# A change to a kernel

A Trainium2 kernel in raw Bass. Each change is traced through the code before it is run; then its result is given, and at the end why.

## The inputs

From the reference program:

~~~python
D_MODEL = 2048
BATCH = 1
SEQ = 256
DEPTH = 1
MIX_WIDTH = D_MODEL
POOL_WIDTH = MIX_WIDTH // 2
POOL_WINDOWS = (2, 4, 8, 16)
POOL_GROUP = POOL_WIDTH // len(POOL_WINDOWS)
FOX_WIDTH = MIX_WIDTH - POOL_WIDTH
FOX_HEADS = 8
FOX_HEAD_DIM = FOX_WIDTH // FOX_HEADS
Q_BLOCK = 128
IN_COLS = POOL_WIDTH + 3 * FOX_WIDTH + FOX_HEADS
N_MEM = 256
XATTN_HEADS = 4
XATTN_HEAD_DIM = D_MODEL // XATTN_HEADS
PEER_HEADS = 8
PEER_KEYS = 128
PEER_EXPERTS = PEER_KEYS * PEER_KEYS
PEER_QUERY_DIM = 256
PEER_HALF = PEER_QUERY_DIM // 2
PEER_TOPK = 16
PEER_TOKEN_CHUNK = 128
EPS = 1e-6
kernel_name = "hymba_pool_fox_peer_layer"
_drawn_inputs = setup_inputs
def setup_inputs(seed: int = 0) -> dict:
    key = jax.random.key(seed)
    ks = jax.random.split(key, 24)
    n = jax.random.normal
    D = D_MODEL
    f32 = jnp.float32
    return {
        "x": n(ks[0], (BATCH, SEQ, D), f32),
        "mem": n(ks[1], (BATCH, N_MEM, D), f32),
        "mix_norm": 1.0 + 0.05 * n(ks[2], (DEPTH, D), f32),
        "w_in": n(ks[3], (DEPTH, D, IN_COLS), f32) * D ** -0.5,
        "b_forget": 3.0 + 0.1 * n(ks[4], (DEPTH, FOX_HEADS), f32),
        "pool_w": n(ks[5], (DEPTH, len(POOL_WINDOWS), POOL_GROUP, POOL_GROUP), f32) * POOL_GROUP ** -0.5,
        "pool_scale": 1.0 + 0.1 * n(ks[6], (DEPTH, POOL_WIDTH), f32),
        "w_out": n(ks[7], (DEPTH, MIX_WIDTH, D), f32) * MIX_WIDTH ** -0.5,
        "xattn_norm": 1.0 + 0.05 * n(ks[8], (DEPTH, D), f32),
        "mem_norm": 1.0 + 0.05 * n(ks[9], (DEPTH, D), f32),
        "xattn_wq": n(ks[10], (DEPTH, D, D), f32) * D ** -0.5,
        "xattn_wk": n(ks[11], (DEPTH, D, D), f32) * D ** -0.5,
        "xattn_wv": n(ks[12], (DEPTH, D, D), f32) * D ** -0.5,
        "xattn_wo": n(ks[13], (DEPTH, D, D), f32) * D ** -0.5,
        "peer_norm": 1.0 + 0.05 * n(ks[14], (DEPTH, D), f32),
        "peer_wq": n(ks[15], (DEPTH, D, PEER_HEADS * PEER_QUERY_DIM), f32) * D ** -0.5,
        "peer_sub_keys": n(ks[16], (DEPTH, PEER_HEADS, 2, PEER_KEYS, PEER_HALF), f32) * PEER_HALF ** -0.5,
        "peer_u": n(ks[17], (DEPTH, PEER_EXPERTS, D), f32) * D ** -0.5,
        "peer_v": n(ks[18], (DEPTH, PEER_EXPERTS, D), f32) * 0.3,
        "final_norm": 1.0 + 0.05 * n(ks[19], (D,), f32),
    }
def setup_inputs(seed=0):
    import zlib
    import numpy as np
    out = dict(_drawn_inputs(seed))
    spreads = {}
    factors = {'b_forget': 24.424, 'xattn_norm': 5.683, 'mem_norm': 4.429, 'peer_norm': 6.705}
    for name, (base, spread) in spreads.items():
        noise = np.random.default_rng([zlib.crc32(name.encode()), seed]).standard_normal(out[name].shape)
        drawn = base * np.exp(spread * noise) if base else spread * noise
        out[name] = __import__('jax').numpy.asarray(drawn.astype(out[name].dtype))
    for name, factor in factors.items():
        out[name] = (out[name] * factor).astype(out[name].dtype)
    return out
~~~

## The kernel

This version passes the check below. Parts that the changes do not touch are left out, as marked.

~~~python
import concourse.bass as bass
from concourse import mybir
from contextlib import ExitStack
class Steps:
    def __init__(self, engine, semaphore, passed=None):
        self.engine, self.semaphore, self.passed, self.n = engine, semaphore, passed, 0
    def __call__(self, instruction, apart=False):
        instruction.then_inc(self.semaphore, 1)
        self.n, self.steps = self.n + 1, self.steps + 1
        self.engine.wait_ge(self.semaphore, self.n)
        if apart:
            self.engine.sem_inc(self.passed, 1)
    steps = 0
    def enter(self, i, per_turn):
        self.start, self.steps, self.per_turn = self.n, 0, per_turn
        self.n = i * per_turn + self.start
    def leave(self, turns):
        assert self.steps == self.per_turn, (self.steps, self.per_turn)
        self.n = self.start + turns * self.per_turn
# ... lines 20 to 23 left out
):
    F32, F32R, BF16, U32 = mybir.dt.float32, mybir.dt.float32r, mybir.dt.bfloat16, mybir.dt.uint32
    ALU, ACT, AX = mybir.AluOpType, mybir.ActivationFunctionType, mybir.AxisListType
    P = 128
    S, D = x.shape[1], x.shape[2]
    TT = S // P
    KT = D // P
    PW = pool_scale.shape[1]
    FH = b_forget.shape[1]
# ... lines 33 to 38 left out
    PH = peer_sub_keys.shape[1]
    KEYS = peer_sub_keys.shape[3]
    TOP = 16
    EPS = 1e-6
    LOW, MASKED = -3.0e38, -1.0e30
    assert TT == 2 and FD == P and XT == 4 and KEYS == P and S == mem.shape[1]
    CW, KC = 512, 2
    CH = KT // KC
# ... lines 47 to 50 left out
    ITEMS = {}
    at = 0
    for name, cols in (("in", PW + 3 * (D - PW)), ("k", D), ("v", D), ("out", D), ("q", D), ("o", D), ("peer", D)):
# ... lines 54 to 57 left out
    GROUPS = TT * PH
    def rows(w):
        return w.rearrange("o (k p) n -> p (o k) n", p=P)
    base = 16512
    KB = 1024
    at_h, at_t1, at_t2 = base, base + 16 * KB, base + 48 * KB
    at_k, at_v, at_f = base + 80 * KB, base + 96 * KB, base + 120 * KB
    at_raw, at_split, at_small = base + 140 * KB, base + 156 * KB, base + 188 * KB
    small = [at_small]
    def put(name, shape, dt, offset=None):
        size = 4 if dt != BF16 else 2
        for n in shape[1:]:
            size *= n
        if offset is None:
            offset, small[0] = small[0], small[0] + (size + 31) // 32 * 32
        return nc.alloc_sbuf_tensor_at(name, shape, dt, offset=offset)
# ... lines 74 to 77 left out
    SLOTS = 3 * RING
# ... lines 79 to 99 left out
    scores = put("scores", [P, TT, PH * 2 * KEYS], F32, at_v)
    skT = put("skT", [P, PH * 2, KEYS], F32, at_v + 16 * KB)
    foxv = put("foxv", [P, TT, FH * P], F32, at_f)
    foxs = put("foxs", [P, FH, 3 * P], F32, at_f + 8 * KB)
    pad = 16
    winA = put("winA", [P, GT, pad + S], F32, at_f + 8 * KB)
    winB = put("winB", [P, GT, pad + S], F32, at_f + 8 * KB + 2304)
    fz, fa, fe, fones = (put(n, [FH, S], F32, at_f + (16 + k) * KB) for k, n in enumerate(("fz", "fa", "fe", "fones")))
    hs = put("hs", [P, 2, TT, CW], F32, at_f)
    qs = put("qs", [P, 2, XT, S], F32, at_f)
    xp = put("xp", [P, XH, TT, S], F32, at_f + 8 * KB)
    xpT = put("xpT", [P, 2, TT, S], F32, at_f)
# ... lines 112 to 119 stand in the diff
    ident = put("ident", [P, P], F32)
    mask = put("mask", [P, 2 * P], F32)
    zeros = put("zeros", [P, CW], BF16)
    junk = put("junk", [P, 2, CW], BF16)
# ... lines 124 to 126 left out
    G_MIX, G_MEM, G_X, G_PEER, G_POOL = 0, KT, 2 * KT, 3 * KT, 4 * KT
    bf = put("bf", [FH, 1], F32)
    warm = put("warm", [P, 1], F32)
# ... lines 130 to 133 left out
    xfac = put("xfac", [P, TT], F32)
    fmax = put("fmax", [P, FH, TT], F32)
    fneg = put("fneg", [P, FH, TT], F32)
# ... lines 137 to 142 stand in the diff
    xrec = put("xrec", [P, 2, TT], F32)
    cur = put("cur", [P, 2, KEYS], F32, at_f + 8 * KB)
    rest = put("rest", [P, 2, KEYS], F32, at_f + 9 * KB)
    top = put("top", [P, 2, TOP], F32)
    top_at = put("top_at", [P, 2, TOP], U32)
    cand = put("cand", [P, TOP, TOP], F32, at_f + 10 * KB)
    cand_rest = put("cand_rest", [P, TOP, TOP], F32, at_f + 11 * KB)
    best = put("best", [P, TOP], F32)
# ... lines 151 to 168 stand in the diff
    w_q_r, w_o_r, w_peer_r = rows(xattn_wq), rows(xattn_wo), rows(peer_wq)
    u_rows, v_rows = peer_u.rearrange("o n d -> (o n) d"), peer_v.rearrange("o n d -> (o n) d")
    with ExitStack() as ctx:
        acc = ctx.enter_context(nc.psum_tensor("acc", [P, 2, 2, CW], F32))
        misc = ctx.enter_context(nc.psum_tensor("misc", [P, 4, CW], F32))
        def sem(name):
            return ctx.enter_context(nc.semaphore(name))
        mem_landed, small_landed, pool_landed, gate_landed = sem("mem_landed"), sem("small_landed"), sem("pool_landed"), sem("gate_landed")
        sk_landed, pgain_landed, fgain_landed, out_landed = sem("sk_landed"), sem("pgain_landed"), sem("fgain_landed"), sem("out_landed")
        x_landed = [sem(f"x_landed{t}") for t in range(TT)]
        raw_landed = [sem(f"raw_landed{s}") for s in range(RING)]
        hi_done, lo_even, lo_odd, chunk_used = sem("hi_done"), sem("lo_even"), sem("lo_odd"), sem("chunk_used")
        acc_free, head_done, head_read = sem("acc_free"), sem("head_done"), sem("head_read")
        peer_landed, peer_used = [sem(f"peer_landed{s}") for s in range(SLOTS)], sem("peer_used")
        consts, gains_T, gains_ready, wf_hi_done, wf_ready = sem("consts"), sem("gains_T"), sem("gains_ready"), sem("wf_hi_done"), sem("wf_ready")
        inv_ready = sem("inv_ready")
        squares, var_ready, root_ready, rstd_ready = sem("squares"), sem("var_ready"), sem("root_ready"), sem("rstd_ready")
        normed_ready = [sem(f"normed_ready{t}") for t in range(TT)]
        tr_ready, tr_hi, tr_lo = sem("tr_ready"), sem("tr_hi"), sem("tr_lo")
        f_done, fa_ready, fl_ready, cum_ready = sem("f_done"), sem("fa_ready"), sem("fl_ready"), sem("cum_ready")
        diff_ready, poolT_done = sem("diff_ready"), sem("poolT_done")
        qk_done, qk_read, fneg_ready, fexp_done, fp_ready = sem("qk_done"), sem("qk_read"), sem("fneg_ready"), sem("fexp_done"), sem("fp_ready")
        pT_done, pT_copied, fo_done, fo_hi, fo_lo = sem("pT_done"), sem("pT_copied"), sem("fo_done"), sem("fo_hi"), sem("fo_lo")
        h_copied = sem("h_copied")
        xs_done, xneg_ready, xexp_done, xp_ready = sem("xs_done"), sem("xneg_ready"), sem("xexp_done"), sem("xp_ready")
        xpT_done, xpT_copied, xo_done, xo_hi, xo_lo = sem("xpT_done"), sem("xpT_copied"), sem("xo_done"), sem("xo_hi"), sem("xo_lo")
# ... lines 195 to 202 stand in the diff
        dve_step, act_step, pool_step, passed = sem("dve_step"), sem("act_step"), sem("pool_step"), sem("passed")
        x_squared, table_ready, zero_ready, v_added, y_scaled = sem("x_squared"), sem("table_ready"), sem("zero_ready"), sem("v_added"), sem("y_scaled")
        block = ctx.enter_context(nc.Block())
        def wait_apart(engine, semaphore, value):
            engine.wait_ge(semaphore, value)
            engine.sem_inc(passed, 1)
        HW = CW // 2
        WKC = KC * CW // HW
        FIRST = ITEMS["peer"][0]
        def head_chunk(slot, kt, col, width):
            at = kt * HW + col
            return slot[:, at // CW, at % CW:at % CW + width]
        def xo_bank(u):
# ... lines 216 to 225 stand in the diff
        def _(sp):
            def item(n, w, i, first=False, chunks=range(CH)):
                for j in chunks:
                    if not (first and j < RING):
                        sp.wait_ge((lo_even, lo_odd)[j % 2], n * HALF + (j // 2 - 1))
                    sp.dma_start(raw[:, j % RING, :, :],
                                 w[:, j * KC:(j + 1) * KC, bass.ts(i, CW)]).then_inc(raw_landed[j % RING], 16)
            for t in range(TT):
                sp.dma_start(h[:, t, :], x[0, t * P:(t + 1) * P, :]).then_inc(x_landed[t], 16)
# ... lines 235 to 251 left out
            for name, w in (("k", w_k_r), ("v", w_v_r), ("out", w_out_r), ("q", w_q_r)):
                n0, items = ITEMS[name]
                with sp.Fori(0, items) as i:
                    item(i + n0, w, i)
            n0, items = ITEMS["o"]
# ... lines 257 to 264 left out
            n0, items = ITEMS["peer"]
            for c in range(PC):
                i, j, u = c // CH, c % CH, c % SLOTS
                if c < RING:
                    sp.wait_ge((lo_even, lo_odd)[u % 2], n0 * HALF + (u // 2 - 1))
                elif c < SLOTS:
                    sp.wait_ge(chunk_used, n0 * CH - HALF + (u % RING + 1))
                else:
                    sp.wait_ge(peer_used, c - SLOTS + 1)
                if i == 0:
                    kt = j % HALF * WKC
                    sp.dma_start(praw[:, u, :, :].rearrange("p k (a c) -> p (k a) c", c=HW),
                                 w_peer_r[:, kt:kt + WKC, j // HALF * HW:(j // HALF + 1) * HW]).then_inc(peer_landed[u], 16)
                else:
# ... lines 279 to 284 stand in the diff
                    cols = slice(half * D // 2, (half + 1) * D // 2)
                    sp.dma_start(out[0, c * P:(c + 1) * P, cols], y_out[:, c, cols]).then_inc(out_landed, 16)
            sp.wait_ge(out_landed, 16 * 2 * TT)
        @block.gpsimd
        def _(pool):
            step = Steps(pool, pool_step)
            step(nc.gpsimd.memset(ident[:, :], 0.0))
            nc.gpsimd.affine_select(out=ident[:, :], in_=ident[:, :], compare_op=ALU.not_equal, fill=1.0,
                                    base=0, pattern=[[-1, P]], channel_multiplier=1).then_inc(consts, 1)
            def low_parts(n, half, chunks=None):
                for j in chunks or range(half * HALF, half * HALF + HALF, 2):
                    pool.wait_ge(hi_done, n * CH + (j + 1))
# ... lines 297 to 301 left out
            nc.gpsimd.affine_select(out=mask[:, P:2 * P], in_=mask[:, P:2 * P], compare_op=ALU.is_ge, fill=MASKED,
                                    base=0, pattern=[[-1, P]], channel_multiplier=1).then_inc(consts, 1)
            step(nc.gpsimd.memset(sel[:, :, :], 0.0))
            nc.gpsimd.affine_select(out=sel[:, :, :], in_=sel[:, :, :], compare_op=ALU.not_equal, fill=1.0,
                                    base=0, pattern=[[-1, FH], [0, P]], channel_multiplier=1).then_inc(consts, 1)
# ... lines 307 to 312 stand in the diff
                                allow_small_or_imprecise_dtypes=True))
            for g in range(len(WINDOWS) - 1, -1, -1):
                step(nc.gpsimd.tensor_scalar(inv[:, g, :], inv[:, 0, :], float(WINDOWS[g]), None, ALU.min))
            pool.sem_inc(inv_ready, 1)
            with pool.Fori(1, ITEMS["peer"][0] - 1) as n:
# ... lines 318 to 368 stand in the diff
                for j in chunks or range(half * HALF, half * HALF + HALF):
                    act.wait_ge(raw_landed[j % RING], n * (2 * 16) + 16 * (j // RING + 1))
                    if not first:
                        act.wait_ge(chunk_used, n * CH + (j - RING + 1))
                    nc.scalar.activation(w_hi[:, j % RING, :, :], raw[:, j % RING, :, :], ACT.Copy).then_inc(hi_done, 1)
            def square_sums(src, i, before, fresh=False):
                for t in range(TT):
                    if not fresh:
                        act.wait_ge(squares, before * TT + (t - 1))
                    nc.scalar.activation(junk[:, t, :], src(t), ACT.Square, accum_out=sq[:, t, bass.ds(i, 1)]).then_inc(squares, 1)
# ... lines 379 to 381 left out
            def pair_hi(pair, bank, hi, kt, gain):
                act.wait_ge(tr_ready, pair + 1)
                for kk in range(2):
                    ins = nc.scalar.activation(hi[:, bass.ds(kt + kk, 1), :], misc[:, bank, kk * S:(kk + 1) * S], ACT.Copy,
                                               scale=gains[:, bass.ds(kt + (gain + kk), 1)])
# ... lines 387 to 432 left out
            for g in range(len(WINDOWS)):
                act.wait_ge(poolT_done, g + 1)
                for dt in range(GT):
                    col = G_POOL + g * GT + dt
                    ins = nc.scalar.activation(t1_hi[:, g * GT + dt, :], misc[:, g, dt * S:(dt + 1) * S], ACT.Copy,
                                               scale=gains[:, col:col + 1])
                ins.then_inc(tr_hi, 1)
            for p in range(PAIRS):
                act.wait_ge(tr_ready, PAIR0["mem"] + p + 1)
                for kk in range(2):
                    ins = nc.scalar.activation(t2_hi[:, 2 * p + kk, :], misc[:, p % 4, kk * S:(kk + 1) * S], ACT.Copy,
                                               scale=gains[:, G_MEM + 2 * p + kk:G_MEM + 2 * p + kk + 1])
# ... lines 445 to 467 left out
            n0, items = ITEMS["v"]
# ... lines 469 to 474 left out
            def residual_items(name, hi, gain, pair0, squares0):
                n0, items = ITEMS[name]
# ... lines 477 to 485 left out
            def x_exps(i):
                q = i % 2
                for t in range(TT):
                    act.wait_ge(xneg_ready, i * TT + t + 1)
                    nc.scalar.activation(xp[:, i, t, :], misc[:, 2 * q + t, 0:S], ACT.Exp, bias=xneg[:, q, t:t + 1],
                                         scale=xfac[:, t:t + 1], accum_out=xsum[:, q, t:t + 1]).then_inc(xexp_done, 1)
            residual_items("out", t2_hi, G_X, PAIR0["h1"], 4)
            n0, items = ITEMS["q"]
# ... lines 494 to 502 left out
            for u in range(2 * XH):
                act.wait_ge(xo_done, u + 1)
                nc.scalar.activation(t1_hi[:, 2 * u:2 * u + 2, :], xo_bank(u).rearrange("p (a s) -> p a s", a=2),
                                     ACT.Copy).then_inc(xo_hi, 1)
            residual_items("o", t2f, G_PEER, PAIR0["h2"], 8)
            n0, items = ITEMS["peer"]
            turn_hi(PAIR0["h2"], ITEMS["o"][1] - 1, t2f, G_PEER)
            root(4)
            def gate_exp(g):
# ... lines 512 to 533 stand in the diff
                    if c or i >= 2:
                        act.wait_ge(y_squared, 4 * c + i - 1)
                    nc.scalar.activation(junk[:, i % 2, :], y_sum[:, c, i * CW:(i + 1) * CW], ACT.Square,
                                         accum_out=sq[:, c, i:i + 1]).then_inc(y_squared, 1)
                act.wait_ge(y_var, c + 1)
                nc.scalar.activation(rt[:, c:c + 1], ss[:, c:c + 1], ACT.Sqrt).then_inc(y_root, 1)
                act.wait_ge(y_rstd, c + 1)
                nc.scalar.activation(y_out[:, c, 0:D // 2], y_out[:, c, 0:D // 2], ACT.Copy, scale=rstd[:, c:c + 1]).then_inc(y_scaled, 1)
            def evacuate_queries(i):
                act.wait_ge(peer_used, i * CH + CH)
# ... lines 544 to 550 left out
            def peer_scores(b):
                at, width = score_batch(b)
# ... lines 553 to 561 left out
            at, width = score_batch(0)
            nc.scalar.activation(scores[:, 1, at:at + width], misc[:, 1, 0:width], ACT.Copy, scale=rstd[:, 1:2]).then_inc(second_scores, 1)
            gate_exp(0)
# ... lines 565 to 568 left out
            gate_exp(1)
            evacuate_queries(2)
            peer_scores(3)
# ... lines 572 to 590 stand in the diff
            step = Steps(dve, dve_step, passed=passed)
            def low_parts(n, half, chunks=None):
                for j in chunks or range(half * HALF + 1, half * HALF + HALF, 2):
                    dve.wait_ge(hi_done, n * CH + (j + 1))
                    nc.vector.tensor_tensor(w_lo[:, j % RING, :, :], raw[:, j % RING, :, :],
                                            w_hi[:, j % RING, :, :].bitcast(F32), ALU.subtract).then_inc(lo_odd, 1)
            def reciprocal_root(k, sums):
                if sums is not None:
                    dve.wait_ge(squares, sums)
                    step(nc.vector.tensor_reduce(ss[:, :], sq[:, :, :], AX.X, ALU.add))
                nc.vector.tensor_scalar(ss[:, :], ss[:, :], 1.0 / D, EPS, ALU.mult, ALU.add).then_inc(var_ready, 1)
# ... lines 602 to 631 left out
            for half in range(2):
                cols = slice(half * D // 2, (half + 1) * D // 2)
# ... lines 634 to 812 left out
            n0, items = ITEMS["q"]
# ... lines 814 to 843 left out
            n0, items = ITEMS["peer"]
# ... lines 845 to 847 left out
            at, width = score_batch(0)
# ... lines 849 to 851 left out
            def top16(rows):
# ... lines 853 to 858 left out
                    nc.vector.max_index(places[:, 0:8], maxima[:, 0:8], values)
                each(lambda values, left, maxima, places: nc.vector.match_replace(left, maxima[:, 0:8], values, LOW), True)
# ... lines 861 to 867 stand in the diff
                                             top[:, 1, :].unsqueeze(1).to_broadcast([P, TOP, TOP]), ALU.add), apart=True)
                top16([(cand[:, :, :].rearrange("p a b -> p (a b)"), cand_rest[:, :, :].rearrange("p a b -> p (a b)"), best, pos)])
                nc.vector.tensor_scalar(neg_best[:, :], best[:, 0:1], -1.0, None, ALU.mult).then_inc(nbest_ready, 1)
                nc.vector.tensor_scalar(ab[:, 0, :], pos[:, :], 4, None, ALU.logical_shift_right)
                step(nc.vector.tensor_scalar(ab[:, 1, :], pos[:, :], TOP - 1, None, ALU.bitwise_and))
                step(nc.vector.tensor_tensor(hot[:, :, :, :].rearrange("p a k i -> p (a k) i"),
                                             ab[:, :, :].rearrange("p a k -> p (a k)").unsqueeze(2).to_broadcast([P, 2 * TOP, TOP]),
# ... lines 875 to 893 stand in the diff
                    if not (first and k == 0):
# ... lines 895 to 924 stand in the diff
                step(nc.vector.tensor_tensor(y_out[:, c, 0:D // 2], y_sum[:, c, 0:D // 2], final_gain[:, 0:D // 2], ALU.mult))
                dve.wait_ge(y_squared, 4 * (c + 1))
                step(nc.vector.tensor_reduce(ss[:, c:c + 1], sq[:, c, :], AX.X, ALU.add))
                nc.vector.tensor_scalar(ss[:, c:c + 1], ss[:, c:c + 1], 1.0 / D, EPS, ALU.mult, ALU.add).then_inc(y_var, 1)
                dve.wait_ge(y_root, c + 1)
                nc.vector.reciprocal(rstd[:, c:c + 1], rt[:, c:c + 1]).then_inc(y_rstd, 1)
# ... lines 931 to 984 stand in the diff
            def chunk_ready(n, j):
                pe.wait_ge((lo_even, lo_odd)[j % 2], n * HALF + (j // 2 + 1))
            def products(n, q, hi, lo, turned, between={}, ready=None):
                pe.wait_ge(acc_free, n + 1)
                for j in range(CH):
# ... lines 990 to 993 left out
                    for kk in range(KC):
                        kt = j * KC + kk
                        first, last = kt == 0, kt == KT - 1
# ... lines 997 to 1051 left out
            for f in range(FH):
                for t in range(TT):
# ... lines 1054 to 1056 left out
                    keys = (t + 1) * P
# ... lines 1058 to 1168 left out
            def p_scores(b, ts=range(TT)):
# ... lines 1170 to 1179 left out
                for t in ts:
                    if b == 0:
                        pe.wait_ge(head_read, t + 1)
                    for c in cs:
                        at = (c - cs[0]) * KEYS
# ... lines 1185 to 1196 left out
            n0, items = ITEMS["peer"]
# ... lines 1198 to 1217 left out
            def query_item(i, between):
# ... lines 1219 to 1223 left out
                for j in range(CH):
                    c = i * CH + j
                    pe.wait_ge(peer_landed[c % SLOTS], 16 * (c // SLOTS + 1))
                    for kk in range(KC):
                        kt = j * KC + kk
                        for ct in range(CT):
                            ins = nc.tensor.matmul(acc[:, q, ct // 2, ct % 2 * S:(ct % 2 + 1) * S], praw[:, c % SLOTS, kk, ct * P:(ct + 1) * P],
                                                   t2f[:, kt, :], start=kt == 0 and ct % 2 == 0, stop=kt == KT - 1 and ct % 2 == 1,
                                                   skip_group_check=True)
                    ins.then_inc(peer_used, 1)
                    if j == between:
                        p_scores(i)
            query_item(1, 0)
            query_item(2, HALF - 1)
# ... lines 1238 to 1265 stand in the diff
def kernel(**inputs):
    import numpy as _np
# ... lines 1268 to 1282 left out
~~~

## The check

Each version is built for the chip and then run in the instruction-level simulator with its race detector on. The run must end, and the outputs must be finite and agree with the reference within bounds. A version can fail by a data race, a semaphore race, a deadlock, NaN or inf, wrong values, a read of memory that it has not written, or a refusal by the build. The simulator fills memory that was never written with NaN and refuses most reads of bytes that still belong to an earlier tile.

## Change 1, to the kernel above

~~~diff
--- before.py
+++ after.py
@@ -112,8 +112,20 @@
     skraw = put("skraw", [P, PH * 2, P], F32, at_f + 8 * KB)
     pq = put("pq", [P, 2, CT, S], F32, at_f)
     u_ring = put("u_ring", [P, 4, D], F32, at_t1)
-    v_ring = put("v_ring", [P, 4, D], F32, at_split)
-    final_gain = put("final_gain", [P, D], F32, at_raw)
+    DENSE = 40
+    FROM = KEYS - DENSE
+    WB = 8
+    BATCHES = P // WB
+    HS = TOP * PH
+    v_parts = (put("v_low", [P, 2, D], F32, at_t2 + 16 * KB), put("v_high", [P, 2, D], F32, at_split + 16 * KB),
+               put("v_more", [P, 2, D], F32, at_k))
+    VS = 4
+    V2S = 6
+    wT = (put("wT0", [P, DENSE, P], F32, at_raw), put("wT1", [P, DENSE, P], F32, at_v))
+    final_gain = put("final_gain", [P, D], F32, at_raw + 20 * KB)
+    hotB = put("hotB", [P, 2, WB, DENSE], F32, at_raw + 28 * KB)
+    listsT = put("listsT", [P, 3, P], F32, at_raw + 28 * KB + 2560)
+    hotA = put("hotA", [P, 2, WB, P], F32, at_f)
     product = put("product", [P, D], BF16, at_f + 16 * KB)
     y_sum = put("y_sum", [P, TT, D], F32, at_t2)
     y_out = put("y_out", [P, TT, D], F32, at_t2 + 16 * KB)
@@ -137,6 +149,7 @@
     fsum = put("fsum", [P, FH, TT], F32)
     frec = put("frec", [P, FH, TT], F32)
     pT = put("pT", [P, 2, 3 * P], F32)
+    lists = put("lists", [P, 3, TT, HS], F32, small[0] - 3 * KB)
     xmax = put("xmax", [P, 2, TT], F32)
     xneg = put("xneg", [P, 2, TT], F32)
     xsum = put("xsum", [P, 2, TT], F32)
@@ -151,18 +164,17 @@
     pos = put("pos", [P, TOP], U32)
     ab = put("ab", [P, 2, TOP], U32)
     hot = put("hot", [P, 2, TOP, TOP], F32, at_f + 12 * KB)
-    picked = put("picked", [P, 2, TOP], F32)
     iota = put("iota", [P, TOP], F32)
     neg_best = put("neg_best", [P, 1], F32)
     exps = put("exps", [P, TOP], F32)
     exp_sum = put("exp_sum", [P, 1], F32)
     exp_rec = put("exp_rec", [P, 1], F32)
     gate = put("gate", [P, 2, TOP], F32)
-    idx_u = put("idx_u", [P, 2, TOP], U32)
-    idx_v = put("idx_v", [P, 2, TOP], U32)
+    idx = put("idx", [P, GROUPS, TOP], U32)
+    low_wts = put("low_wts", [P, GROUPS, TOP], F32)
+    keys = put("keys", [P, KEYS], F32)
     dots = put("dots", [P, 2, TOP], F32)
     acts = put("acts", [P, 2, TOP], F32)
-    wts = put("wts", [P, 2, TOP], F32)
     diag = put("diag", [P, 4, P], F32, at_f + 14 * KB)
     assert small[0] <= 229344, small[0]
     w_in_r, w_k_r, w_v_r, w_out_r = rows(w_in), rows(xattn_wk), rows(xattn_wv), rows(w_out)
@@ -195,8 +207,11 @@
         skT_done, skT_copied, ps_done = sem("skT_done"), sem("skT_copied"), sem("ps_done")
         first_scores, second_scores, scores_ready = sem("first_scores"), sem("second_scores"), sem("scores_ready")
         u_landed = [sem(f"u_landed{s}") for s in range(4)]
-        v_landed = [sem(f"v_landed{s}") for s in range(4)]
-        routed, idx_v_ready, nbest_ready, gexp_done = sem("routed"), sem("idx_v_ready"), sem("nbest_ready"), sem("gexp_done")
+        v_landed = [sem(f"v_landed{s}") for s in range(VS)]
+        late_landed = [sem(f"late_landed{s}") for s in range(V2S)]
+        tile_landed = [sem(f"tile_landed{s}") for s in range(4)]
+        routed, nbest_ready, gexp_done = sem("routed"), sem("nbest_ready"), sem("gexp_done")
+        lists_done, hot_ready, wT_done, wT_copied, tile_used = sem("lists_done"), sem("hot_ready"), sem("wT_done"), sem("wT_copied"), sem("tile_used")
         dot_done, gelu_done, wts_ready, diag_ready, v_used = sem("dot_done"), sem("gelu_done"), sem("wts_ready"), sem("diag_ready"), sem("v_used")
         y_gained, y_rstd = sem("y_gained"), sem("y_rstd")
         y_done, y_added, y_squared, y_var, y_root, y_ready = sem("y_done"), sem("y_added"), sem("y_squared"), sem("y_var"), sem("y_root"), sem("y_ready")
@@ -216,10 +231,15 @@
             return acc[:, 1, u % 2, :] if u % 4 < 2 else misc[:, u % 4, :]
         PAIRS = KT // 2
         PAIR0 = {"x": 0, "mem": PAIRS, "h1": 2 * PAIRS, "h2": 3 * PAIRS}
-        BY_DVE = [2, 5, 8, 11, 12, 13, 14, 15]
-        BY_PE = [k for k in range(TOP) if k not in BY_DVE]
         PC = CH * ITEMS["peer"][1]
         AHEAD = 12
+        TILE0 = PH * TOP
+        def v_slot(i):
+            return v_parts[i // 2][:, i % 2, :]
+        def v_share(p):
+            if p < 2:
+                return range(0)
+            return range(8 * (p - 2), 8 * (p - 1)) if p < PH else range(48 + 10 * (p - PH), 58 + 10 * (p - PH))
         def score_batch(b):
             return (b * HW, HW) if b < 2 else ((b - 1) * CW, CW)
         @block.sync
@@ -279,6 +299,12 @@
                     sp.dma_start(praw[:, u, :, :], w_peer_r[:, j * KC:(j + 1) * KC, i * CW:(i + 1) * CW]).then_inc(peer_landed[u], 16)
             sp.wait_ge(scores_ready, items)
             sp.dma_start(final_gain[:, :], final_norm.rearrange("(o d) -> o d", o=1).to_broadcast([P, D])).then_inc(fgain_landed, 16)
+            for t in range(DENSE):
+                if t < 4:
+                    sp.wait_ge(dot_done, GROUPS * TOP - 4 + t + 1)
+                else:
+                    sp.wait_ge(tile_used, t - 3)
+                sp.dma_start(u_ring[:, t % 4, :], v_rows[(FROM + t) * KEYS:(FROM + t + 1) * KEYS, :]).then_inc(tile_landed[t % 4], 16)
             for c in range(TT):
                 for half in range(2):
                     sp.wait_ge((y_scaled, y_ready)[half], c + 1)
@@ -307,6 +333,8 @@
             low_parts(1, 0)
             nc.gpsimd.memset(zeros[:, :], 0.0).then_inc(consts, 1)
             nc.gpsimd.memset(fones[:, :], 1.0).then_inc(consts, 1)
+            nc.gpsimd.iota(keys[:, :], pattern=[[1, KEYS]], base=0, channel_multiplier=0,
+                           allow_small_or_imprecise_dtypes=True)
             nc.gpsimd.iota(iota[:, :], pattern=[[1, TOP]], base=0, channel_multiplier=0,
                            allow_small_or_imprecise_dtypes=True).then_inc(consts, 1)
             step(nc.gpsimd.iota(inv[:, 0, :], pattern=[[1, S]], base=1, channel_multiplier=0,
@@ -318,51 +346,41 @@
                 low_parts(n, 1)
                 low_parts(n + 1, 0)
             low_parts(ITEMS["peer"][0] - 1, 1)
-            def gather_u(p, q, k, fresh=False):
-                if not (fresh and k < 4):
-                    wait_apart(pool, dot_done, p * TOP + (k - 3))
+            def gather_u(p, k):
+                n = p * TOP + k
+                if n >= 4:
+                    pool.wait_ge(dot_done, n - 3)
                 nc.gpsimd.indirect_dma_start(
                     out=u_ring[:, k % 4, :], out_offset=None, in_=u_rows,
-                    in_offset=bass.IndirectOffsetOnAxis(ap=idx_u[:, q, k:k + 1], axis=0)).then_inc(u_landed[k % 4], 16)
-            def gather_v(g, q, k, fresh=False):
-                if not (fresh and k < 4):
-                    wait_apart(pool, v_used, g * TOP + (k - 3))
+                    in_offset=bass.IndirectOffsetOnAxis(ap=idx[:, p, k:k + 1], axis=0)).then_inc(u_landed[k % 4], 16)
+            def gather_v(n, slot, landed):
                 nc.gpsimd.indirect_dma_start(
-                    out=v_ring[:, k % 4, :], out_offset=None, in_=v_rows,
-                    in_offset=bass.IndirectOffsetOnAxis(ap=idx_v[:, q, k:k + 1], axis=0)).then_inc(v_landed[k % 4], 16)
-            def period(p, q):
-                pool.wait_ge(routed, p + 1)
-                pool.wait_ge(idx_v_ready, p)
-                for k in range(TOP):
-                    gather_u(p, q, k)
-                    gather_v(p - 1, 1 - q, k)
+                    out=v_slot(slot), out_offset=None, in_=v_rows,
+                    in_offset=bass.IndirectOffsetOnAxis(ap=idx[:, n // TOP, n % TOP:n % TOP + 1], axis=0),
+                    bounds_check=FROM * KEYS - 1, oob_is_err=False).then_inc(landed, 16)
             pool.wait_ge(routed, 1)
             pool.wait_ge(chunk_used, ITEMS["peer"][0] * CH)
             for k in range(TOP):
-                gather_u(0, 0, k, fresh=True)
-            pool.wait_ge(routed, 2)
-            for k in range(AHEAD):
-                gather_u(1, 1, k)
-            pool.wait_ge(idx_v_ready, 1)
-            pool.wait_ge(peer_used, PC)
-            for k in range(TOP):
-                gather_v(0, 0, k, fresh=True)
-                if k + AHEAD < TOP:
-                    gather_u(1, 1, k + AHEAD)
-            with pool.Fori(1, GROUPS // 2) as b:
-                period(b * 2, 0)
-                period(b * 2 + 1, 1)
-            pool.wait_ge(idx_v_ready, GROUPS)
-            for k in range(TOP):
-                if k - 4 in BY_DVE:
-                    pool.wait_ge(v_added, BY_DVE.index(k - 4) + 1)
-                elif k >= 4:
-                    pool.wait_ge(v_used, (GROUPS - 1) * TOP + BY_PE.index(k - 4) + 1)
+                gather_u(0, k)
+            for p in range(1, GROUPS):
+                pool.wait_ge(routed, p + 1)
+                share = v_share(p)
+                for k in range(TOP):
+                    gather_u(p, k)
+                    for n in share[k * len(share) // TOP:(k + 1) * len(share) // TOP]:
+                        if n >= VS:
+                            pool.wait_ge(v_used, n - VS + 1)
+                        elif n == 2:
+                            pool.wait_ge(peer_used, PC - CH)
+                        gather_v(n, n % VS, v_landed[n % VS])
+            for m in range(TILE0):
+                if m >= V2S:
+                    pool.wait_ge(v_added, m - V2S + 1)
+                elif m < VS:
+                    pool.wait_ge(v_used, TILE0 - VS + m + 1)
                 else:
-                    pool.wait_ge(v_used, (GROUPS - 1) * TOP + k - 3)
-                nc.gpsimd.indirect_dma_start(
-                    out=v_ring[:, k % 4, :], out_offset=None, in_=v_rows,
-                    in_offset=bass.IndirectOffsetOnAxis(ap=idx_v[:, 1, k:k + 1], axis=0)).then_inc(v_landed[k % 4], 16)
+                    pool.wait_ge(dot_done, GROUPS * TOP)
+                gather_v(TILE0 + m, m % V2S, late_landed[m % V2S])
         @block.scalar
         def _(act):
             def high_parts(n, half, first=False, chunks=None):
@@ -512,22 +530,34 @@
                 act.wait_ge(nbest_ready, g + 1)
                 nc.scalar.activation(exps[:, :], best[:, :], ACT.Exp, bias=neg_best[:, 0:1],
                                      accum_out=exp_sum[:, 0:1]).then_inc(gexp_done, 1)
-            def diagonals(g, q, ks=range(TOP), fresh=False):
-                act.wait_ge(wts_ready, g + 1)
-                for k in ks:
-                    if not fresh:
-                        act.wait_ge(v_used, g * TOP + (k - 3))
-                    nc.scalar.activation(diag[:, k % 4, :], ident[:, :], ACT.Copy, scale=wts[:, q, k:k + 1]).then_inc(diag_ready, 1)
+            def diagonals(ns):
+                for n in ns:
+                    act.wait_ge(wts_ready, n // TOP + 1)
+                    if n >= 4:
+                        act.wait_ge(v_used, n - 3)
+                    nc.scalar.activation(diag[:, n % 4, :], ident[:, :], ACT.Copy,
+                                         scale=low_wts[:, n // TOP, n % TOP:n % TOP + 1]).then_inc(diag_ready, 1)
+            def weights_T(b):
+                c, t = b // BATCHES, b % BATCHES * WB
+                act.wait_ge(wT_done, b + 1)
+                nc.scalar.activation(wT[c][:, :, t:t + WB], acc[:, 0, b % 2, 0:WB * DENSE].rearrange("p (t x) -> p x t", x=DENSE),
+                                     ACT.Copy).then_inc(wT_copied, 1)
             def gelu(g, q, c):
                 act.wait_ge(dot_done, g * TOP + TOP)
                 nc.scalar.activation(acts[:, q, :], dots[:, q, :], ACT.Gelu, scale=rstd[:, c:c + 1]).then_inc(gelu_done, 1)
-            def period(p, q, c, second=False, last=False):
-                if second:
-                    diagonals(p - 1, 1 - q, range(4), fresh=True)
-                if not last:
+            def period(p):
+                if p + 1 < GROUPS:
                     gate_exp(p + 1)
-                diagonals(p - 1, 1 - q, range(4 if second else 0, TOP))
-                gelu(p, q, c)
+                share = v_share(p)
+                diagonals(share[:4])
+                if p >= PH:
+                    weights_T(2 * (p - PH))
+                    diagonals(share[4:7])
+                    weights_T(2 * (p - PH) + 1)
+                    diagonals(share[7:])
+                else:
+                    diagonals(share[4:])
+                gelu(p, p % 2, p // PH)
             def finish(c):
                 for i in range(4):
                     act.wait_ge(y_added, 4 * c + i + 1)
@@ -572,19 +602,14 @@
             gelu(0, 0, 0)
             evacuate_queries(items - 1)
             peer_scores(items)
-            period(1, 1, 0, second=True)
-            for c in range(TT):
-                with act.Fori(c * PH // 2 + 1 - c, (c + 1) * PH // 2 - c) as b:
-                    period(b * 2, 0, c)
-                    period(b * 2 + 1, 1, c)
+            gate_exp(2)
+            gelu(1, 1, 0)
+            for p in range(2, GROUPS):
+                period(p)
+            nc.scalar.activation(warm[:, :], zeros[:, 0:1], ACT.Sqrt).then_inc(table_ready, 1)
+            for b in range(BATCHES, 2 * BATCHES):
+                weights_T(b)
             finish(0)
-            period(GROUPS - 2, 0, 1)
-            period(GROUPS - 1, 1, 1, last=True)
-            nc.scalar.activation(warm[:, :], zeros[:, 0:1], ACT.Sqrt).then_inc(table_ready, 1)
-            act.wait_ge(wts_ready, GROUPS)
-            for m, k in enumerate(BY_PE):
-                act.wait_ge(v_used, (GROUPS - 1) * TOP + m - 3)
-                nc.scalar.activation(diag[:, m % 4, :], ident[:, :], ACT.Copy, scale=wts[:, 1, k:k + 1]).then_inc(diag_ready, 1)
             finish(1)
         @block.vector
         def _(dve):
@@ -861,7 +886,7 @@
                 each(lambda values, left, maxima, places: nc.vector.max(maxima[:, 8:16], left), True)
                 each(lambda values, left, maxima, places: nc.vector.max_index(places[:, 8:16], maxima[:, 8:16], left), True)
             def route(g, q, c, head):
-                step(nc.vector.tensor_copy(cur[:, :, :], scores[:, c, bass.ds(head * (2 * KEYS), 2 * KEYS)].rearrange("p (a k) -> p a k", a=2)),
+                step(nc.vector.tensor_copy(cur[:, :, :], scores[:, c, head * (2 * KEYS):(head + 1) * (2 * KEYS)].rearrange("p (a k) -> p a k", a=2)),
                      apart=True)
                 top16([(cur[:, a, :], rest[:, a, :], top[:, a, :], top_at[:, a, :]) for a in range(2)])
                 step(nc.vector.tensor_tensor(cand[:, :, :], top[:, 0, :].unsqueeze(2).to_broadcast([P, TOP, TOP]),
@@ -875,19 +900,33 @@
                                              iota[:, :].unsqueeze(1).to_broadcast([P, 2 * TOP, TOP]), ALU.is_equal))
                 step(nc.vector.tensor_tensor(hot[:, :, :, :], hot[:, :, :, :],
                                              top_at[:, :, :].unsqueeze(2).to_broadcast([P, 2, TOP, TOP]), ALU.mult))
-                step(nc.vector.tensor_reduce(picked[:, :, :], hot[:, :, :, :], AX.X, ALU.add))
-                nc.vector.scalar_tensor_tensor(idx_u[:, q, :], picked[:, 0, :], float(KEYS), picked[:, 1, :],
+                at = slice(g % PH * TOP, (g % PH + 1) * TOP)
+                step(nc.vector.tensor_reduce(lists[:, 0:2, c, at], hot[:, :, :, :], AX.X, ALU.add))
+                nc.vector.scalar_tensor_tensor(idx[:, g, :], lists[:, 0, c, at], float(KEYS), lists[:, 1, c, at],
                                                ALU.mult, ALU.add).then_inc(routed, 1)
             def gates(g, q):
                 dve.wait_ge(gexp_done, g + 1)
                 step(nc.vector.reciprocal(exp_rec[:, :], exp_sum[:, :]))
                 step(nc.vector.tensor_scalar(gate[:, q, :], exps[:, :], exp_rec[:, 0:1], None, ALU.mult))
-            ROUTE_STEPS = 1 + 4 + 1 + 4 + 4 + 2
-            def weights(g, q, fresh=False):
+            def weights(g):
+                c, at = g // PH, slice(g % PH * TOP, (g % PH + 1) * TOP)
                 dve.wait_ge(gelu_done, g + 1)
-                if not fresh:
-                    dve.wait_ge(diag_ready, g * TOP - (TOP - 1))
-                nc.vector.tensor_tensor(wts[:, q, :], acts[:, q, :], gate[:, q, :], ALU.mult).then_inc(wts_ready, 1)
+                step(nc.vector.tensor_tensor(lists[:, 2, c, at], acts[:, g % 2, :], gate[:, g % 2, :], ALU.mult))
+                nc.vector.scalar_tensor_tensor(low_wts[:, g, :], lists[:, 0, c, at], float(FROM), lists[:, 2, c, at],
+                                               ALU.is_lt, ALU.mult).then_inc(wts_ready, 1)
+            def take_lists(c):
+                dve.wait_ge(lists_done, c + 1)
+                step(nc.vector.tensor_copy(listsT[:, :, :].rearrange("p a t -> p (a t)"), acc[:, 1, 0, 0:3 * P]))
+            def one_hots(b):
+                t, q = b % BATCHES * WB, b % 2
+                if b >= 2:
+                    dve.wait_ge(wT_done, b - 1)
+                nc.vector.tensor_tensor(hotA[:, q, :, :], listsT[:, 1, t:t + WB].unsqueeze(2).to_broadcast([P, WB, KEYS]),
+                                        keys[:, :].unsqueeze(1).to_broadcast([P, WB, KEYS]), ALU.is_equal)
+                step(nc.vector.tensor_tensor(hotB[:, q, :, :], listsT[:, 0, t:t + WB].unsqueeze(2).to_broadcast([P, WB, DENSE]),
+                                             keys[:, FROM:].unsqueeze(1).to_broadcast([P, WB, DENSE]), ALU.is_equal))
+                nc.vector.tensor_tensor(hotB[:, q, :, :], hotB[:, q, :, :], listsT[:, 2, t:t + WB].unsqueeze(2).to_broadcast([P, WB, DENSE]),
+                                        ALU.mult).then_inc(hot_ready, 1)
             def dot_products(g, q, c, ks, first=False):
                 for k in ks:
                     dve.wait_ge(u_landed[k % 4], g * (16 * TOP // 4) + 16 * (k // 4 + 1))
@@ -895,30 +934,38 @@
                         dve.wait_ge(dot_done, g * TOP + k)
                     nc.vector.tensor_tensor_reduce(out=product[:, :], in0=u_ring[:, k % 4, :], in1=hn[:, c, :], scale=1.0, scalar=0.0,
                                                    op0=ALU.mult, op1=ALU.add, accum_out=dots[:, q, k:k + 1]).then_inc(dot_done, 1)
-            def period(g, q, c, next_c, next_head, last=False):
-                for s in range(4):
-                    dve.wait_ge(v_landed[s], g * (16 * TOP // 4) - 16 * TOP // 4)
-                dve.wait_ge(routed, g + 1)
-                nc.vector.tensor_copy(idx_v[:, q, :], idx_u[:, q, :]).then_inc(idx_v_ready, 1)
-                weights(g - 1, 1 - q)
-                dve.wait_ge(wts_ready, g)
-                if not last:
-                    route(g + 1, 1 - q, next_c, next_head)
+            def period(g):
+                q, c = g % 2, g // PH
+                weights(g - 1)
+                if g + 1 < GROUPS:
+                    if g + 1 < PH:
+                        dve.wait_ge(scores_ready, (g + 1) // 2 + 1)
+                    route(g + 1, 1 - q, (g + 1) // PH, (g + 1) % PH)
                     gates(g + 1, 1 - q)
-                dot_products(g, q, c, range(0, TOP))
+                if g < PH:
+                    dot_products(g, q, c, range(0, TOP))
+                else:
+                    if g == PH:
+                        take_lists(0)
+                    dot_products(g, q, c, range(0, 6))
+                    one_hots(2 * (g - PH))
+                    dot_products(g, q, c, range(6, 12))
+                    one_hots(2 * (g - PH) + 1)
+                    dot_products(g, q, c, range(12, TOP))
+            def add_values(m):
+                dve.wait_ge(late_landed[m % V2S], 16 * (m // V2S + 1))
+                if m:
+                    dve.wait_ge(v_added, m)
+                nc.vector.scalar_tensor_tensor(y_sum[:, 1, :], v_slot(m % V2S), low_wts[:, PH + m // TOP, m % TOP:m % TOP + 1],
+                                               (y_sum if m else h)[:, 1, :], ALU.mult, ALU.add).then_inc(v_added, 1)
             def finish(c):
-                k = TOP - 1
-                if c == 0:
-                    dve.wait_ge(y_done, 1)
-                else:
-                    dve.wait_ge(v_landed[k % 4], GROUPS * (16 * TOP // 4))
+                dve.wait_ge(y_done, c + 1)
                 for i in range(4):
                     cols = slice(i * CW, (i + 1) * CW)
                     if c == 0:
                         ins = nc.vector.tensor_tensor(y_sum[:, c, cols], misc[:, i, :], h[:, c, cols], ALU.add)
                     else:
-                        ins = nc.vector.scalar_tensor_tensor(y_sum[:, c, cols], v_ring[:, k % 4, cols], wts[:, 1, k:k + 1],
-                                                             y_sum[:, c, cols], ALU.mult, ALU.add)
+                        ins = nc.vector.tensor_tensor(y_sum[:, c, cols], acc[:, i // 2, i % 2, :], y_sum[:, c, cols], ALU.add)
                     ins.then_inc(y_added, 1)
                 dve.wait_ge(fgain_landed, 16)
                 dve.wait_ge(y_added, 4 * c + 4)
@@ -931,54 +978,33 @@
                 dve.wait_ge(y_rstd, c + 1)
                 nc.vector.scalar_tensor_tensor(y_out[:, c, D // 2:D], y_sum[:, c, D // 2:D], rstd[:, c:c + 1], final_gain[:, D // 2:D],
                                                ALU.mult, ALU.mult).then_inc(y_ready, 1)
-            def two_periods(b, c, next_c, last=False):
-                head = b * 2 - c * PH
-                period(b * 2, 0, c, c, head + 1)
-                period(b * 2 + 1, 1, c, next_c, (head + 2) if next_c == c else 0, last=last)
             route(0, 0, 0, 0)
-            dve.wait_ge(routed, 1)
-            nc.vector.tensor_copy(idx_v[:, 0, :], idx_u[:, 0, :]).then_inc(idx_v_ready, 1)
             dot_products(0, 0, 0, range(0, 4), first=True)
             gates(0, 0)
             dot_products(0, 0, 0, range(4, 8))
             dve.wait_ge(scores_ready, 1)
             route(1, 1, 0, 1)
-            dve.wait_ge(routed, 2)
-            nc.vector.tensor_copy(idx_v[:, 1, :], idx_u[:, 1, :]).then_inc(idx_v_ready, 1)
             dot_products(0, 0, 0, range(8, TOP))
             gates(1, 1)
             dot_products(1, 1, 0, range(0, 8))
-            weights(0, 0, fresh=True)
-            dve.wait_ge(wts_ready, 1)
+            weights(0)
             dot_products(1, 1, 0, range(8, AHEAD))
             dve.wait_ge(scores_ready, 2)
             route(2, 0, 0, 2)
             gates(2, 0)
             dot_products(1, 1, 0, range(AHEAD, TOP))
-            dve.wait_ge(scores_ready, items)
-            HB = PH // 2
-            with dve.Fori(0, HB - 2) as i:
-                step.enter(i, 2 * ROUTE_STEPS)
-                two_periods(i + 1, 0, 0)
-            step.leave(HB - 2)
-            two_periods(HB - 1, 0, 1)
-            with dve.Fori(0, HB - 1) as i:
-                step.enter(i, 2 * ROUTE_STEPS)
-                two_periods(i + HB, 1, 1)
-            step.leave(HB - 1)
+            for g in range(2, GROUPS):
+                period(g)
+            weights(GROUPS - 1)
+            take_lists(1)
+            for b in range(BATCHES):
+                one_hots(BATCHES + b)
+                if b % 2:
+                    add_values(b // 2)
+            for m in range(BATCHES // 2, TILE0):
+                add_values(m)
+            dve.wait_ge(v_added, TILE0)
             finish(0)
-            two_periods(2 * HB - 1, 1, 1, last=True)
-            weights(GROUPS - 1, 1)
-            dve.wait_ge(wts_ready, GROUPS)
-            for m, k in enumerate(BY_DVE[:-1]):
-                dve.wait_ge(v_landed[k % 4], (GROUPS - 1) * (16 * TOP // 4) + 16 * (k // 4 + 1))
-                nc.vector.scalar_tensor_tensor(y_sum[:, 1, :], v_ring[:, k % 4, :], wts[:, 1, k:k + 1], (y_sum if m else h)[:, 1, :],
-                                               ALU.mult, ALU.add).then_inc(v_added, 1)
-                dve.wait_ge(v_added, m + 1)
-                if k == TOP - 5:
-                    dve.wait_ge(y_done, TT)
-                    step(nc.vector.tensor_tensor(y_sum[:, 1, :], acc[:, :, :, :].rearrange("p a b n -> p (a b n)"),
-                                                 y_sum[:, 1, :], ALU.add))
             finish(1)
         @block.tensor
         def _(pe):
@@ -1238,28 +1264,62 @@
             query_item(3, HALF - 1)
             p_scores(4)
             pe.wait_ge(scores_ready, items)
-            for c in range(TT):
-                banks = [misc[:, n, :] for n in range(4)] if c == 0 else [acc[:, n // 2, n % 2, :] for n in range(4)]
-                for o in banks:
-                    nc.tensor.matmul(o, zeros[:, 0:P], zeros[:, :], start=True, stop=False)
-                with pe.Fori(c * PH, (c + 1) * PH - c) as g:
-                    for k in range(TOP):
-                        pe.wait_ge(v_landed[k % 4], g * (16 * TOP // 4) + 16 * (k // 4 + 1))
-                        pe.wait_ge(diag_ready, g * TOP + (k + 1))
-                        for n, o in enumerate(banks):
-                            ins = nc.tensor.matmul(o, diag[:, k % 4, :], v_ring[:, k % 4, n * CW:(n + 1) * CW], start=False, stop=False)
-                        ins.then_inc(v_used, 1)
-                if c == TT - 1:
-                    g = GROUPS - 1
-                    for m, k in enumerate(BY_PE):
-                        pe.wait_ge(v_landed[k % 4], g * (16 * TOP // 4) + 16 * (k // 4 + 1))
-                        pe.wait_ge(diag_ready, g * TOP + m + 1)
-                        for n, o in enumerate(banks):
-                            ins = nc.tensor.matmul(o, diag[:, m % 4, :], v_ring[:, k % 4, n * CW:(n + 1) * CW], start=False, stop=False)
-                        ins.then_inc(v_used, 1)
-                for o in banks:
-                    ins = nc.tensor.matmul(o, zeros[:, 0:P], zeros[:, :], start=False, stop=True)
-                ins.then_inc(y_done, 1)
+            low = [misc[:, n, :] for n in range(4)]
+            high = [acc[:, n // 2, n % 2, :] for n in range(4)]
+            def take_values(n):
+                pe.wait_ge(v_landed[n % VS], 16 * (n // VS + 1))
+                pe.wait_ge(diag_ready, n + 1)
+                for i, o in enumerate(low):
+                    ins = nc.tensor.matmul(o, diag[:, n % 4, :], v_slot(n % VS)[:, i * CW:(i + 1) * CW], start=False, stop=False)
+                ins.then_inc(v_used, 1)
+            def turn_lists(c):
+                pe.wait_ge(wts_ready, (c + 1) * PH)
+                for a in range(3):
+                    ins = nc.tensor.transpose(acc[:, 1, 0, a * P:(a + 1) * P], lists[:, a, c, :], ident[:, :])
+                ins.then_inc(lists_done, 1)
+            def scatter_weights(b):
+                pe.wait_ge(hot_ready, b + 1)
+                if b >= 2:
+                    pe.wait_ge(wT_copied, b - 1)
+                for t in range(WB):
+                    ins = nc.tensor.matmul(acc[:, 0, b % 2, t * DENSE:(t + 1) * DENSE], hotA[:, b % 2, t, :], hotB[:, b % 2, t, :],
+                                           start=True, stop=True)
+                ins.then_inc(wT_done, 1)
+            def dense_tile(t, c):
+                for i, o in enumerate((low, high)[c]):
+                    ins = nc.tensor.matmul(o, wT[c][:, t, :], u_ring[:, t % 4, i * CW:(i + 1) * CW], start=c == 1 and t == 0, stop=t == DENSE - 1)
+                return ins
+            for o in low:
+                nc.tensor.matmul(o, zeros[:, 0:P], zeros[:, :], start=True, stop=False)
+            for p in range(2, GROUPS):
+                share = v_share(p)
+                for n in share[:4]:
+                    take_values(n)
+                if p >= PH:
+                    if p == PH:
+                        turn_lists(0)
+                    scatter_weights(2 * (p - PH))
+                    for n in share[4:7]:
+                        take_values(n)
+                    scatter_weights(2 * (p - PH) + 1)
+                    for n in share[7:]:
+                        take_values(n)
+                else:
+                    for n in share[4:]:
+                        take_values(n)
+            turn_lists(1)
+            for b in range(BATCHES, 2 * BATCHES):
+                scatter_weights(b)
+            pe.wait_ge(wT_copied, 2 * BATCHES)
+            for t in range(DENSE):
+                pe.wait_ge(tile_landed[t % 4], 16 * (t // 4 + 1))
+                ins = dense_tile(t, 0)
+                if t < DENSE - 4:
+                    dense_tile(t, 1).then_inc(tile_used, 1)
+            ins.then_inc(y_done, 1)
+            for t in range(DENSE - 4, DENSE):
+                ins = dense_tile(t, 1)
+            ins.then_inc(y_done, 1)
 _INS = ['x', 'mem', 'mix_norm', 'w_in', 'b_forget', 'pool_w', 'pool_scale', 'w_out', 'xattn_norm', 'mem_norm', 'xattn_wq',
         'xattn_wk', 'xattn_wv', 'xattn_wo', 'peer_norm', 'peer_wq', 'peer_sub_keys', 'peer_u', 'peer_v', 'final_norm']
 _OUTS = [((1, 256, 2048), 'float32')]
~~~

### Trace

1. Hunks in order.
 - Buffers: `v_ring` gives way to `v_parts` (six slots in three places). New are `wT`, `hotA`, `hotB`, `listsT`, and `lists` over `pT`. `final_gain` moves.
 - Small buffers: `picked`, `idx_u`, `idx_v`, `wts` go; `idx`, `low_wts`, `keys` come.
 - Semaphores: `idx_v_ready` goes; `late_landed`, `tile_landed`, `lists_done`, `hot_ready`, `wT_done`, `wT_copied`, `tile_used` come.
 - Sync: 40 dense tiles of `v_rows` go into `u_ring`.
 - Pool: an iota for `keys`; unrolled gathers with `v_share` and a bounds check.
 - Scalar: `diagonals`, `weights_T`, an unrolled `period`.
 - Vector: lists, one-hots, `add_values`, an unrolled `period`.
 - Tensor: `take_values`, `turn_lists`, `scatter_weights`, `dense_tile`.

2. Space. In KB from `base`: `wT0` takes 140 to 160 (40*128*4 = 20 KB), `final_gain` 160 to 168, `hotB` 2560 B, and `listsT` 1536 B ends at 172. `v_high` takes 172 to 188. Nothing overlaps. `lists` is 3*2*128*4 = 3072 B, exactly the `pT` just before it. The small area grows by 2560 - 512 = 2048 B; its total depends on left-out lines.

3. Does `v_high` overwrite live `praw` chunks? The printed lines do not give `praw`'s address. If its 12 slots of 4 KB start at 140, `v_high` is slots 8 to 11. The last chunk there is c = 23, and `pool.wait_ge(peer_used, PC - CH)` is 24 before n = 2. Under that layout the chunk has been used.

4. Skipped rows. The bound is index <= 88*128 - 1, and `low_wts` is (`lists[:, 0]` < 88) * weight, so a skipped row has weight 0. The slot then holds older bytes times 0, which stays finite if those bytes are finite floats. The earlier owners of the `at_k` and `at_t2` bytes are in left-out lines.

5. Scatter shapes. `hotA[:, q, t, :]` is [128 slots, 128 second keys] and `hotB` is [128 slots, 40]. The output is 8*40 = 320 columns of one bank, inside the 512 limit. Each matmul there has `start=True, stop=True`, so clearing the bank's bits harms no open sum: the Trainium skill's PSUM page says that bits are cleared and data is not. `weights_T` rearranges to [P, 40, 8], which matches `wT[c][:, :, t:t + WB]`.

6. Score waits on Vector: `(g + 1) // 2 + 1` gives 2 for head 3, 3 for heads 4 and 5, 4 for heads 6 and 7. `score_batch` puts heads 2,3 / 4,5 / 6,7 in batches 2, 3 and 4, so each head is covered.

7. Early periods, p = 2. Pool issues n = 0..7 at odd k. For n = 4 it waits `v_used` 1, given by `take_values(0)`, which needs `v_landed[0]` 16 and `diag_ready` 1. Scalar's diagonal needs `wts_ready` 1, from `weights(0)`, which Vector ran earlier. Vector's dots in period 2 wait on nothing from Tensor, so `gather_u(2, k)` keeps moving. This period advances.

8. Period p = 8 brings a new cross wait: Vector now waits on Tensor before its dots. Can that wait be met? On Vector, `period(8)` runs `weights(7)`, `route(9)`, `gates(9)`, then `if g == PH: take_lists(0)`, and only after that `dot_products(g, q, c, range(0, 6))`. `take_lists(0)` begins with `dve.wait_ge(lists_done, c + 1)`, value 1. At that point `dot_done` is 8*16 = 128.

9. Who raises `lists_done`? Tensor's `turn_lists(0)`. In its loop at p = 8, `for n in share[:4]: take_values(n)` comes first, and `turn_lists(0)` after. `v_share(8)` is `range(48, 58)`, so Tensor must first take 48, 49, 50 and 51. `take_values(50)` waits `v_landed[2]` for 16*(50//4 + 1) = 208, a count that only the gather of n = 50 completes.

10. When does Pool issue n = 50? The slice at k is `share[k * 10 // 16:(k + 1) * 10 // 16]`.
 - k = 0: [0:0], nothing.
 - k = 1: [0:1], n = 48.
 - k = 2: [1:1], nothing.
 - k = 3: [1:2], n = 49.
 - k = 4: [2:3], n = 50, but `gather_u(8, 4)` stands before it in the same turn.
 - `gather_u(8, 4)` has n = 132 and does `pool.wait_ge(dot_done, n - 3)`, value 129.

11. Could 129 arrive some other way? `dot_done` is incremented only in `dot_products`. The 129th is the first dot of group 8, behind `take_lists(0)` on Vector. Could period 7 have fetched n = 50 already? `v_share(7)` is `range(40, 48)`, so no. The late gathers in `for m in range(TILE0)` come after the whole p loop and use `late_landed`. No other line raises `v_landed[2]`.

12. The cycle: Vector waits for `lists_done` 1; Tensor, before giving it, waits for `v_landed[2]` 208; Pool, before issuing that gather, waits for `dot_done` 129; Vector gives that only after `lists_done` 1. Every wait sits in program order on its own engine, and no timing changes it.

13. Do earlier waits of this period get met? `weights(7)` needs `gelu_done` 8, from Scalar's `period(7)`, whose diagonals 40..47 need `wts_ready` 3. `route(9)` raises `routed` to 10, and Scalar's `gate_exp(9)` follows at once. So Vector does arrive at `take_lists(0)`. Scalar then stalls in `diagonals` or at `weights_T(0)`, and Sync stalls on `dot_done` 253.

14. Remaining places, briefly. `listsT` is rewritten by `take_lists(1)` only after Tensor has passed `hot_ready` 16, so its readers are done. `keys` is assigned locally in the tensor function, which never reads the tensor of that name; whether the vector function also assigns it is in left-out lines.

15. Weighing: the space, the scatter and the score waits hold on the printed lines; the stale rows rest partly on left-out owners. The cycle at group 8 is certain on every schedule and comes before any output is written. The forecast is a deadlock, with Vector at `lists_done`, Tensor at `v_landed[2]` and Pool at `dot_done`.

Verdict before the run: it deadlocks (chance of passing: 3 in 100).

### Result

The version deadlocked.

~~~text
DeadlockException: Deadlock detected!
simulate(): machine quiescent with 7 timeline(s) still parked — deadlock:
  Core 0: PL waits for DVE, DVE waits for PE, PE waits for PL.
  The program has branches, so an instruction said to be still to come may never run.
  Core 0: PL is stuck at I-1599 (RegisterMove, just before kernel.py:353): dot_done (Sem207) is 128 and must be >= 129. DVE I-13758 (ISA, kernel.py:935) would add 1, but comes 3 instructions after I-6067, where DVE is stuck; 127 more instructions would add to it.
  Core 0: DVE is stuck at I-6067 (TensorCopy, kernel.py:919): lists_done (Sem202) is 0 and must be >= 1. PE I-12338 (Matmult, kernel.py:1278) would add 1, but comes 12 instructions after I-12324, where PE is stuck; 1 more instruction would add to it.
  Core 0: PE is stuck at I-12324 (EventSemaphore, just before kernel.py:1273): v_landed2 (Sem187) is 192 and must be >= 208. PL I-1604 (DMACopy, kernel.py:357) would add 16, but comes 3 instructions after I-1599, where PL is stuck; 19 more instructions would add to it.
  Core 0: SP is stuck at I-701 (DMACopy, kernel.py:307): dot_done (Sem207) is 128 and must be >= 253. DVE I-13758 (ISA, kernel.py:935) would add 1, but comes 3 instructions after I-6067, where DVE is stuck; 127 more instructions would add to it.
  Core 0: ACT is stuck at I-4045 (Activation, kernel.py:543): wT_done (Sem204) is 0 and must be >= 1. PE I-12347 (Matmult, kernel.py:1285) would add 1, but comes 20 instructions after I-12324, where PE is stuck; 31 more instructions would add to it.
~~~

## Trying a fix

Step 12's cycle is the message: DVE needs `lists_done` 1, PE needs `v_landed2` 208 (now 192), PL needs `dot_done` 129 (now 128). SP and ACT wait behind it. `turn_lists(0)` needs only group-7 weights, so it must precede the takes of period 8.

~~~diff
--- before.py
+++ after.py
@@ -1294,9 +1294,9 @@
             for p in range(2, GROUPS):
                 share = v_share(p)
+                if p == PH:
+                    turn_lists(0)
                 for n in share[:4]:
                     take_values(n)
                 if p >= PH:
-                    if p == PH:
-                        turn_lists(0)
                     scatter_weights(2 * (p - PH))
                     for n in share[4:7]:
~~~

`turn_lists(0)` now waits only for `wts_ready` 8, which Vector raises before `take_lists(0)`, so the dots of group 8 can start. Later `one_hots` waits in the periods name scatters of the previous period, whose gathers need only dots already free to run. No count or space changes. What remains is anything hidden until now: stale bytes in skipped rows, buffers over left-out owners, and the dense tail. Those weigh moderately against a pass. Chance of passing: 77 in 100.

The patched version passed the check.

The run confirms that with `turn_lists(0)` first the ring is gone and the check passes; the patched version was not run on a chip. The patch cures the fault and gives up no earlier take: Scalar makes the diagonal of 48 only after `gate_exp(9)`, which waits for `route(9)`, and that stands behind `weights(7)` on Vector, so Tensor could not take 48 or 49 before `wts_ready` 8 in either version. "needs only group-7 weights" is false: it needs those of groups 0 to 7. "need only dots" is false: those gathers also wait for `v_used`. By the code, six dots ahead of `take_lists(0)` would also do.

## Why change 1 failed

The deciding rule comes from the code: each engine's waits stand in program order, and each needs an increment that follows the next engine's wait. Before the change, the value gathers that Vector's waits ahead of a group's dots hung on were interleaved with the group before or an earlier one, whose dots had run. A chip would hang too, since the Trainium skill lists an unsatisfiable set of semaphore waits as a cause of hangs.

The trace in hindsight. The forecast was right. Steps 8 to 12 decided it and hold. Step 13 left Scalar at `diagonals` or `weights_T(0)`; the message settles it at `wT_done` 1, since diagonals 48 to 51 need `wts_ready` 4 and `v_used` up to 48, both already given. Its `dot_done` 253 for Sync is confirmed. Step 3 rested on a guessed `praw` address, step 4 on left-out owners of the slots, step 14 on left-out Vector lines. The patched version, with those lines unchanged, raised none of these doubts in the simulator, which settles nothing about the chip.

To carry over. When a change makes an engine wait on another in the middle of a prefetch ring, list at that turn, for each engine, the waits that precede the awaited increment, down to the gather index and its required count, and check that they do not close a cycle.
